# A change to a kernel

A Trainium2 kernel in Tile. Each change is traced through the code before it is run; then its result is given, and at the end why.

## The inputs

From the reference program:

~~~python
D_MODEL = 1024
BATCH = 1
SEQ = 256
DEPTH = 2
HEAD_DIM = 64
ATT_HEADS = D_MODEL // 128
ATT_WIDTH = ATT_HEADS * HEAD_DIM
DILATED_CONFIGS = ((128, 1), (512, 4), (2048, 16))
BLOCK = 128
ROPE_THETA = 10000.0
RWKV_HEAD = 64
RWKV_HEADS = D_MODEL // 128
RWKV_WIDTH = RWKV_HEADS * RWKV_HEAD
DECAY_LORA = 64
AAA_LORA = 64
GATE_LORA = 128
RWKV_COLS = 3 * RWKV_WIDTH + DECAY_LORA + AAA_LORA + GATE_LORA
GMLP_CHUNK = 128
GMLP_GROUPS = 8
GMLP_WIDTH = D_MODEL // 2
GMLP_GROUP_DIM = GMLP_WIDTH // GMLP_GROUPS
N_BRANCH = 3
IN_COLS = 3 * ATT_WIDTH + RWKV_COLS + 2 * GMLP_WIDTH + N_BRANCH * D_MODEL
D_FF = 2816
CONV_WIDTH = 3
RMS_EPS = 1e-6
LN_EPS = 1e-5
GN_EPS = 64e-5
kernel_name = 'hybrid_gated_parallel_mixer_block'
~~~

The reference program's inputs, by name, type and shape:

~~~text
x: float32 [1, 256, 1024]
c: float32 [1, 1024]
w_ada: float32 [2, 1024, 6144]
b_ada: float32 [2, 6144]
norm_mix: float32 [2, 1024]
w_in: float32 [2, 1024, 7424]
rwkv_mu: float32 [2, 1792]
rwkv_w0: float32 [2, 512]
rwkv_w_up: float32 [2, 64, 512]
rwkv_a0: float32 [2, 512]
rwkv_a_up: float32 [2, 64, 512]
rwkv_g_up: float32 [2, 128, 512]
rwkv_k_k: float32 [2, 512]
rwkv_k_a: float32 [2, 512]
rwkv_r_k: float32 [2, 8, 64]
rwkv_gn_w: float32 [2, 512]
rwkv_gn_b: float32 [2, 512]
gmlp_ln_g: float32 [2, 512]
gmlp_ln_b: float32 [2, 512]
gmlp_w_s: float32 [2, 8, 128, 128]
gmlp_b_s: float32 [2, 8, 128]
w_branch: float32 [2, 3, 512, 1024]
w_out: float32 [2, 1024, 1024]
norm_ffn: float32 [2, 1024]
ffn_w_up: float32 [2, 1024, 5632]
ffn_conv_w: float32 [2, 3, 2816]
ffn_conv_b: float32 [2, 2816]
ffn_w_down: float32 [2, 2816, 1024]
norm_final: float32 [1024]
~~~

## The kernel

This version passes the check below. Parts that the changes do not touch are left out, as marked.

~~~python
import heapq
import math
from contextlib import ExitStack
import numpy as np
import concourse.bass as bass
import concourse.tile as tile
from concourse import mybir
from concourse._compat import with_exitstack
F32 = mybir.dt.float32
F32R = mybir.dt.float32r
I32 = mybir.dt.int32
AF = mybir.ActivationFunctionType
OP = mybir.AluOpType
AX = mybir.AxisListType
D = 1024
S = 256
L = 2
KT = D // 128
DFF = 2816
FT = DFF // 128
RMS_EPS = 1e-6
LN_EPS = 1e-5
GN_EPS = 64e-5
KAPPA = math.exp(-0.5)
C = 64
NCH = S // C
# ... lines 27 to 29 left out
VCOL = {}
_o = 0
for _n, _w in (("nm", 8), ("nf", 8), ("bada", 48), ("mu", 14), ("w0", 4), ("a0", 4), ("kk", 4), ("ka", 4),
               ("rk", 4), ("gnw", 4), ("gnb", 4), ("cw", 66), ("cb", 22)):
    VCOL[_n] = _o
    _o += _w
VL = _o
VN = VL * L + 8 + 130
CCOL = {}
_o = 0
for _n, _w in (("ropec", 256), ("ropes", 256), ("abias", 384), ("mdiag", 64), ("moff", 64), ("mlow", 64),
               ("mincl", 64), ("reset", 512), ("bones", 128), ("hind", 2), ("tril", 128), ("bsel", 64)):
    CCOL[_n] = _o
    _o += _w
CN = _o
NCHUNK = 72
AHEAD = 2
ADA_AT = [3 + 5 * _i // 2 for _i in range(12)] + [39 + 3 * _i // 2 for _i in range(20)] + [76 + 8 * _i for _i in range(8)]
ADA = []
for _l in range(L):
    for _a in (0, 3):
        ADA += [((_l, _a + 1, _j), (_l, _a, _j)) for _j in range(8)]
        ADA += [((_l, _a + 2, 2 * _j), (_l, _a + 2, 2 * _j + 1)) for _j in range(4)]
H = (slice(0, 64), slice(64, 128))
class Op:
    __slots__ = ("eng", "cost", "emit", "deps", "raw", "succ", "cp", "ready", "end", "left", "w", "i")
class Plan:
    LAT = {("ACT", "DVE"): 0.135, ("ACT", "PE"): 0.27, ("ACT", "POOL"): 0.17, ("DVE", "ACT"): 0.13,
# ... lines 58 to 60 left out
    DMA_LAT = 0.95
    DMA_ISSUE = 1.1
    DMA_BW = 360e3
    def lat(self, a, b, raw=True):
        if a.eng == b.eng:
            return self.LAT[a.eng, a.eng] if raw else 0.0
        return self.DMA_LAT if a.eng == "SP" else self.LAT.get((a.eng, b.eng), 0.13)
    def __init__(self, nc):
        self.nc = nc
        self.ops = []
        self.hist = {}
        self.free = {}
        self.last_main = None
        self.weight = 1.0
    @staticmethod
    def region(ap):
        st, n = ap.ap[0]
        name = ap.tensor.name
        if st == 0:
            return name, (0, 1 << 30, 0, 1 << 30)
        p0, f0 = divmod(ap.offset, st)
        f1 = f0 + 1 + sum(a * (b - 1) for a, b in ap.ap[1:])
        return name, (p0, p0 + n, f0, f1)
    def regions(self, aps, whole):
        r = []
        for a in aps:
            if a is None:
                continue
            n, g = self.region(a)
            if whole(n):
                g = (0, 1 << 30, 0, 1 << 30)
            r.append((n, g))
        return r
    def add(self, eng, cost, emit, outs, ins, main=False, after=None):
        o = Op()
        o.eng, o.cost, o.emit, o.w = eng, cost, emit, self.weight
        o.deps, o.succ, o.cp, o.ready, o.end, o.left = set(), [], 0.0, 0.0, None, 0
        if after is not None:
            o.deps.add(after)
        o.raw = set()
        o.i = len(self.ops)
        whole = lambda n: n.startswith(("bk", "sc"))
        rd = [x for x in self.regions(ins, whole) if x[0] in self.known]
        wr = [x for x in self.regions(outs, whole) if x[0] in self.known]
        def hit(a, b):
            return a[0] < b[1] and b[0] < a[1] and a[2] < b[3] and b[2] < a[3]
        def covers(a, b):
            return a[0] <= b[0] and a[1] >= b[1] and a[2] <= b[2] and a[3] >= b[3]
        for n, g in rd:
            for h in self.hist.get(n, ()):
                if h[2] and hit(g, h[0]):
                    o.deps.add(h[1])
                    o.raw.add(h[1])
        for n, g in wr:
            hs = self.hist.get(n, [])
            keep = []
            for h in hs:
                if hit(g, h[0]):
                    if h[1] is not o:
                        o.deps.add(h[1])
                    if covers(g, h[0]) and not (self.dense.get(n) and False):
                        if self.full(n, outs, g):
                            continue
                keep.append(h)
            self.hist[n] = keep
        for n, g in rd:
            self.hist.setdefault(n, []).append((g, o, False))
        for n, g in wr:
            self.hist.setdefault(n, []).append((g, o, True))
        if main:
            if self.last_main is not None:
                o.deps.add(self.last_main)
            self.last_main = o
        self.ops.append(o)
        return o
    known = None
    dense = {}
    def full(self, name, outs, g):
        for a in outs:
            if a is not None and a.tensor.name == name:
                n = 1
                for _, b in a.ap[1:]:
                    n *= b
                if (g[3] - g[2]) == n or g[1] == 1 << 30:
                    return True
        return False
    def flush(self):
# ... lines 148 to 163 left out
        def push(o):
            heapq.heappush(wait.setdefault(o.eng, []), (o.ready, o.i, o))
        for o in ops:
            if not o.left:
                push(o)
        n = len(ops)
        while n:
# ... lines 171 to 193 left out
            if e == "SP":
                self.free[e] = st + 0.5
                d = max(self.free.get("dma", 0.0), st + self.DMA_ISSUE) + o.cost
                self.free["dma"] = d
                o.end = d
            else:
                self.free[e] = o.end = st + o.cost
            n -= 1
            for s in o.succ:
                s.ready = max(s.ready, o.end + self.lat(o, s, o in s.raw))
                s.left -= 1
                if not s.left:
                    push(s)
        self.ops = []
def _n(ap):
    n = 1
    for _, b in ap.ap[1:]:
        n *= b
    return n
def _psum(*aps):
    return any(a.tensor.name.startswith("bk") for a in aps)
@with_exitstack
def decoder(ctx: ExitStack, tc: tile.TileContext, xT, crow_d, cst_d, vec_d, wada, stream, small, lnrow, bsrow, out):
    nc = tc.nc
    P = Plan(nc)
    known = P.known = set()
    pers = ctx.enter_context(tc.tile_pool(name="pers", bufs=1))
    psum = ctx.enter_context(tc.tile_pool(name="psum", bufs=1, space=bass.MemoryType.PSUM))
    dram = ctx.enter_context(tc.tile_pool(name="dram", bufs=1, space=bass.MemoryType.DRAM))
    ctx.enter_context(tc.manual_schedule())
    def new(pool, shape, name, dt=F32):
        t = pool.tile(list(shape), dt, name=name, tag=name, bufs=1)
        known.add(t.tensor.name)
        return t
    def pe(mms, main=False):
        cost, outs, ins = 0.0, [], []
        for m in mms:
            o, a, b = m[0], m[1], m[2]
            if len(m) == 3:
                cost += 0.112
            else:
                cost += max((_n(b) / 2400 + 0.0015) * (1 if a.dtype == F32R else 4), 0.107 if a.dtype == F32R else 0.16)
            outs.append(o)
            ins += [a, b]
        def emit():
            for m in mms:
                if len(m) == 3:
                    nc.tensor.transpose(m[0], m[1], m[2])
                else:
                    nc.tensor.matmul(m[0], m[1], m[2], start=m[3], stop=m[4], skip_group_check=len(m) > 5)
        P.add("PE", cost, emit, outs, ins, main)
    def act(o, a, f, scale=1.0, bias=0.0, accum=None):
        sa, ba = not isinstance(scale, float), not isinstance(bias, float)
        cost = 0.1 + _n(a) / 1200 + (0.19 if sa or ba else 0) + (0.2 if accum is not None else 0)
        def emit():
            k = {}
            if scale != 1.0 if not sa else True:
                k["scale"] = scale
            if ba:
                k["bias"] = bias
            if accum is not None:
                k["accum_out"] = accum
            nc.scalar.activation(o, a, f, **k)
        P.add("ACT", cost, emit, [o, accum], [a, scale if sa else None, bias if ba else None])
    def acopy(o, a):
        P.add("ACT", 0.1 + _n(a) / 1200, lambda: nc.scalar.copy(o, a), [o], [a])
    def vcopy(o, a):
        c = 0.07 + _n(a) / (960 if _psum(o, a) else 1920)
        P.add("DVE", c, lambda: nc.vector.tensor_copy(o, a), [o], [a])
    def tt(o, a, b, op, eng="DVE"):
        e = nc.vector if eng == "DVE" else nc.gpsimd
        c = 0.07 + _n(a) / 960 if eng == "DVE" else 0.15 + _n(a) / 470
        P.add(eng, c, lambda: e.tensor_tensor(o, a, b, op=op), [o], [a, b])
    def mul(o, a, b, eng="DVE"):
        tt(o, a, b, OP.mult, eng)
    def add(o, a, b, eng="DVE"):
        tt(o, a, b, OP.add, eng)
    def sub(o, a, b, eng="DVE"):
        tt(o, a, b, OP.subtract, eng)
    def ts(o, a, s1, s2, op0, op1=None):
        c = 0.07 + _n(a) / (960 if _psum(o, a) else 1920)
        ins = [a] + [x for x in (s1, s2) if x is not None and not isinstance(x, (int, float))]
        def emit():
            if op1 is None:
                nc.vector.tensor_scalar(o, a, s1, None, op0=op0)
            else:
                nc.vector.tensor_scalar(o, a, s1, s2, op0=op0, op1=op1)
        P.add("DVE", c, emit, [o], ins)
    def stt(o, a, s, b, op0, op1, accum=None):
        c = 0.13 + _n(a) / 960
        ins = [a, b] + ([] if isinstance(s, (int, float)) else [s])
        k = {} if accum is None else {"accum_out": accum}
        P.add("DVE", c, lambda: nc.vector.scalar_tensor_tensor(o, a, s, b, op0=op0, op1=op1, **k), [o, accum], ins)
    def red(o, a, op, negate=False):
        P.add("DVE", 0.07 + _n(a) / 960,
              lambda: nc.vector.tensor_reduce(o, a, axis=AX.X, op=op, negate=negate), [o], [a])
    def scan(o, a, b):
        P.add("DVE", 0.07 + 2 * _n(a) / 960,
              lambda: nc.vector.tensor_tensor_scan(o, a, b, 0.0, op0=OP.mult, op1=OP.add), [o], [a, b])
    def dma(o, a, after=None):
        size = 4 * math.prod(o.shape)
        return P.add("SP", size / P.DMA_BW, lambda: nc.sync.dma_start(o, a), [o], [a], after=after)
    def memset(o, v, eng="DVE"):
        e = nc.vector if eng == "DVE" else nc.gpsimd
        P.add(eng, 0.1 + _n(o) / 960, lambda: e.memset(o, v), [o], [])
    cst = new(pers, (128, CN), "cst")
    vec = new(pers, (128, VN), "vec")
    x = new(pers, (128, KT, S), "x")
    crow = new(pers, (128, D), "crow")
    dv = new(pers, (128, L, 42), "dv")
    mod = new(pers, (128, L, 48), "mod")
    acol = new(pers, (128, 8), "acol")
    B2 = new(pers, (128, KT, 2), "B2", F32R)
    wb = new(pers, (128, 4), "wb")
    rS = new(pers, (128, S), "rS")
    amod = new(pers, (128, L, 16), "amod")
    hhi = new(pers, (128, KT, S), "hhi", F32R)
    hlo = new(pers, (128, KT, S), "hlo", F32R)
    raws0 = [new(pers, (128, 2048), f"raw{i}") for i in range(2)]
    raws = [raws0]
    whis = [new(pers, (128, 1024), f"whi{i}", F32R) for i in range(4)]
    wlos = [new(pers, (128, 1024), f"wlo{i}", F32R) for i in range(4)]
    bdX = new(pers, (128, 8, 128), "bdX")
    bdU = new(pers, (128, 8, 128), "bdU")
    bdV = new(pers, (128, 8, 128), "bdV")
    bdA = new(pers, (128, 8, 128), "bdA")
    bdAT = new(pers, (128, 8, 128), "bdAT")
    bdVA = new(pers, (128, 8, 128), "bdVA")
# ... lines 322 to 329 left out
    count = {}
    def ring(key, lst):
        i = count.get(key, 0)
        count[key] = i + 1
        return lst[i % len(lst)]
    def bank(tag="rk"):
        return ring(tag, banks[tag])
    def cc(n, w, o=0):
        a = CCOL[n] + o
        return cst[:, a:a + w]
    ident = vec[:, VN - 128:VN]
    bones = cc("bones", 128)
    one = vec[:, VN - 130:VN - 129]
    def vv(l, n, i=0, w=1):
        a = l * VL + VCOL[n] + i
        return vec[:, a:a + w]
    nfin = vec[:, L * VL:L * VL + 8]
    def v3(ap, n=2):
        return ap.rearrange("p (n t) -> p n t", n=n)
    def ada_col(l, seg, j, w, eng):
        i = count["col"] = (count.get("col", 0) + 1) % 8
        col = acol[:, i:i + 1]
        if eng == "DVE":
            stt(w, w, 1.0, crow, OP.mult, OP.mult, col)
        else:
            mul(w, w, crow, "POOL")
            act(w, w, AF.Copy, accum=col)
        if seg in (1, 4):
            a = (0 if seg == 1 else 8) + j
            stt(amod[:, l, a:a + 1], col, dv[:, l, 26 + a:27 + a], vv(l, "nm" if seg == 1 else "nf", j),
                OP.add, OP.mult)
        else:
            a = seg * 8 + j
            add(mod[:, l, a:a + 1], col, vv(l, "bada", a))
    def ada_piece():
        i = pos["ada"]
        pos["ada"] += 1
        raw = ring("raw", raws[0])
        dma(raw, wada[i])
        for n, c in enumerate(ADA[i]):
            ada_col(*c, raw[:, n * 1024:(n + 1) * 1024], "POOL")
    pos = {"load": 0, "ada": 8}
    loaded = []
    lds = []
    def load():
        for _ in range(ADA_AT.count(pos["load"])):
            ada_piece()
        raw = ring("raw", raws[0])
        lds.append(dma(raw, stream[pos["load"]]))
        pos["load"] += 1
        halves = []
        for h in range(2):
            hi, lo = ring("whi", whis), ring("wlo", wlos)
            src = raw[:, h * 1024:(h + 1) * 1024]
            acopy(hi, src)
            sub(lo, src, hi.bitcast(F32))
            halves.append((hi, lo))
        loaded.append(halves)
    def chunk():
        if not loaded:
            load()
        return loaded.pop(0)
    def mm3(ps, wh, wl, xh, xl, first, last):
        return [(ps, wh, xh, first, False), (ps, wh, xl, False, False), (ps, wl, xh, False, last)]
    def mm3t(ps, xh, xl, wh, wl, first, last):
        return [(ps, xh, wh, first, False), (ps, xh, wl, False, False), (ps, xl, wh, False, last)]
    def hk(k):
        return hhi[:, k, :], hlo[:, k, :]
    def gemm2(tag="mm", src=hk, pb=None):
        hv = chunk()
        ps = bank(tag)
        for n in range(2):
            wh, wl = hv[n]
            for k0 in range(0, KT, 2):
                g = []
                for k in (k0, k0 + 1):
                    wk = (wh[:, k * 128:(k + 1) * 128], wl[:, k * 128:(k + 1) * 128])
                    g += mm3(ps[:, n * 256:(n + 1) * 256], *wk, *src(k), k == 0, k == KT - 1)
                    if pb is not None:
                        g += [(pb[:, 2 * n:2 * n + 2], w, B2[:, k, :], n == 0 and k == 0 and i == 0,
                               n == 1 and k == KT - 1 and i == 1, 1) for i, w in enumerate(wk)]
                pe(g, True)
        return ps
    def gemm_side(m):
        hvs = [chunk() for _ in range(m)]
        pss = [bank("mm") for _ in range(m)]
        for k in range(KT):
            for hv, ps in zip(hvs, pss):
                g = []
                for n, (wh, wl) in enumerate(hv):
                    o = slice(k * 128, (k + 1) * 128)
                    g += [x + (1,) for x in mm3(ps[:, n * 256:(n + 1) * 256], wh[:, o], wl[:, o], *hk(k),
                                                k == 0 and n == 0, k == KT - 1 and n == 1)]
                pe(g, True)
        return pss
    def gemm_tok(rh, rl):
        pss = [bank("mm") for _ in range(2)]
        for c in range(2):
            hv = chunk()
            for k4 in range(4):
                for t in range(2):
                    wh, wl = hv[k4 // 2]
                    o = (k4 % 2) * 512
                    k = c * 4 + k4
                    pe(mm3t(pss[t], rh[:, k, t * 128:(t + 1) * 128], rl[:, k, t * 128:(t + 1) * 128],
                            wh[:, o:o + 512], wl[:, o:o + 512], k == 0, k == KT - 1), True)
        return pss
    def rsqrt(xc, y, t):
        ts(t.bitcast(I32), xc.bitcast(I32), 1, None, OP.logical_shift_right)
        ts(y.bitcast(I32), t.bitcast(I32), -1.0, 1597463007.0, OP.mult, OP.add)
        for _ in range(3):
            mul(t, y, y)
            stt(t, t, -0.5, xc, OP.mult, OP.mult)
            stt(y, t, 1.5, y, OP.add, OP.mult)
    def cols(w):
        r = ring("rs", rsy)
        return r[:, 0, 0:w], r[:, 1, 0:w], r[:, 2, 0:w]
    def rstd(sqs):
        ps = bank("at")
        for j in range(4):
            sq = ring("sq", sqs)
            for n in range(2):
                act(sq[:, n, :], x[:, 2 * j + n, :], AF.Square)
            if j < 3:
                add(sq[:, 0, :], sq[:, 0, :], sq[:, 1, :])
            for n in range(1 if j < 3 else 2):
                pe([(ps[:, t:t + 1], sq[:, n, t * 128:(t + 1) * 128], one, j == 0 and t == 0, n == 1 and t == 1, 1)
                    for t in range(2)])
        xc, y, t_ = cols(2)
        ts(xc, ps[:, 0:2], 1.0 / D, RMS_EPS, OP.mult, OP.add)
        rsqrt(xc, y, t_)
        pr = bank("at")
        pe([(pr[:, t * 128:(t + 1) * 128], y[:, t:t + 1].to_broadcast([128, 128]), ident) for t in range(2)])
        acopy(rS, pr[:, 0:S])
    def norm_h(l, which, tmp):
        A = amod[:, l, which * 8:which * 8 + 8]
        B = mod[:, l, which * 24:which * 24 + 8]
        for k in range(KT):
            v = ring("nv", tmp)
            stt(v, x[:, k, :], A[:, k:k + 1], rS, OP.mult, OP.mult)
            act(hhi[:, k, :], v, AF.Identity, bias=B[:, k:k + 1])
            stt(hlo[:, k, :], v, B[:, k:k + 1], hhi[:, k, :].bitcast(F32), OP.add, OP.subtract)
    def ahead(l, which, xk, sqs, tmp):
        A = amod[:, l, which * 8:which * 8 + 8]
        B = mod[:, l, which * 24:which * 24 + 8]
        acopy(B2[:, :, 0], B)
        sub(B2[:, :, 1], B, B2[:, :, 0].bitcast(F32))
        for k in range(KT):
            xh, xl = xk(k)
            act(xh, x[:, k, :], AF.Copy, scale=A[:, k:k + 1])
            stt(xl, x[:, k, :], A[:, k:k + 1], xh.bitcast(F32), OP.mult, OP.subtract)
        rstd(sqs)
        r = []
        for _ in range(AHEAD):
            pb = bank("at")
            r.append((gemm2("mm", xk, pb), pb))
        norm_h(l, which, tmp)
        return r
    def finish(p, pb, o):
        red(wb[:, 0:2], pb[:, 0:4].rearrange("p (n i) -> p n i", n=2), OP.add)
        o3 = v3(o)
        mul(o3, v3(p), rS[:, None, :].to_broadcast([128, 2, S]))
        for n in range(2):
            ts(o3[:, n, :], o3[:, n, :], wb[:, n:n + 1], None, OP.add)
        return o
    def head_rsqrt(sq, scale, eps, op1, rb):
        ps = bank()
        pe([(ps[:, (i * 2 + t) * 2:(i * 2 + t) * 2 + 2], sq[:, i, t * 128:(t + 1) * 128], cc("hind", 2), True, True)
            for i in range(2) for t in range(2)])
        xc, y, t_ = cols(8)
        ts(xc, ps[:, 0:8], scale, eps, OP.mult, op1)
        rsqrt(xc, y, t_)
        rb = rb.rearrange("p n (q a b) -> p (n q) a b", q=2, a=2)
        vcopy(rb.rearrange("p q a b -> p (q a) b"), y[:, :, None].to_broadcast([128, 8, 64]))
        pr = bank()
        pe([(pr[:, q * 128:(q + 1) * 128], rb[:, q].rearrange("p a b -> p (a b)"), ident) for q in range(4)])
        return pr
    def shift_z(l, ps, z, cl):
        for i, m in enumerate(cl):
            p = ps[:, i * S:(i + 1) * S]
            act(z[:, i, :], p, AF.Identity, scale=dv[:, l, m:m + 1])
            stt(z[:, i, 1:], p[:, :S - 1], vv(l, "mu", m), z[:, i, 1:], OP.mult, OP.add)
    def r8(t):
        return t.rearrange("p n (c t) -> p (n c) t", t=C)
    def rwkv_half(l, hf, W, lora, th, xa, sg, yhi, ylo, pk=None):
        n0 = 2 * hf
        zk, zr, zv, sig, aa, cs = W["zk"], W["zr"], W["zv"], W["sig"], W["aa"], W["cs"]
        gt, Dx, kkn, ka, tq = W["gt"], W["Dx"], W["kkn"], W["ka"], W["tt"]
        PB, VK = W["PB"], W["VK"]
        def bnc(rng, i):
            return rng[:, i * S:(i + 1) * S]
        def u8(ps):
            return ps.rearrange("p (u t) -> p u t", u=8)
        def prod(lhs, rhs, w=64):
            ps = bank()
            pe([(ps[:, i * w:(i + 1) * w], a, b, True, True) for i, (a, b) in enumerate(zip(lhs, rhs))])
            return ps.rearrange("p (u t) -> p u t", t=w)
        def units(t):
            return [t[:, u] for u in range(8)]
        def bc(m, n, p=slice(0, 128)):
            return m[p][:, None, :].to_broadcast([p.stop - p.start, n, m.shape[-1]])
        def bd(dst, src, h):
            (acopy if h == 0 else vcopy)(dst[H[h], :, H[h]], src[H[h]])
        shift_z(l, gemm2() if pk is None else pk, zk, (4 + n0, 5 + n0))
        pw = bank()
        pe([(bnc(pw, i), lora[0:64, (n0 + i) * 128:(n0 + i + 1) * 128], th[0:64, :], True, True) for i in range(2)])
# ... lines 536 to 547 left out
        Ei = sig
        act(Ei, cs, AF.Exp, scale=KAPPA)
        for i in range(2):
            act(tq[:, i, :], zk[:, i, :], AF.Square, scale=vv(l, "kk", n0 + i))
        pk = head_rsqrt(tq, 1.0, 1e-24, OP.max, gt)
        for i in range(2):
            stt(kkn[:, i, :], zk[:, i, :], vv(l, "kk", n0 + i), bnc(pk, i), OP.mult, OP.mult)
        mul(ka, kkn, aa)
        for i in range(2):
            ts(aa[:, i, :], aa[:, i, :], vv(l, "ka", n0 + i), dv[:, l, 22 + n0 + i:23 + n0 + i], OP.mult, OP.add)
        mul(zk, zk, aa)
        stt(ka, ka, -1.0, Ei, OP.mult, OP.mult)
        mul(r8(kkn), r8(kkn), Dx[:, :, 0:64])
        A, bt, kt, R = r8(kkn), r8(ka), r8(zk), r8(zr)
        ud = r8(W["cs"])
        for h in range(2):
            bd(bdA, A, h)
        pN = prod(units(bdA), units(bt))
        mul(ud, pN, bc(cc("mdiag", 64), 8))
        for h in H:
            mul(bdU[h, :, h], pN[h], bc(cc("moff", 64), 8, h))
        ud16, blk, Tb, stp, Tc = W["ud16"], W["blk"], W["Tb"], W["stp"], W["Tc"]
        red(ud16, ud.rearrange("p u (b t) -> p u t b", b=4), OP.add)
        sa, sb = ring("sa", scrA), ring("sb", scrB)
        dma(sa.rearrange("u g (t s) -> (g t) u s", t=16), ud16)
        dma(blk, sa.rearrange("u g w -> (u g) w"))
        blk3 = blk.rearrange("p (t s) -> p t s", t=16)
        T = Tb[:, 0].rearrange("p (a b) -> p a b", a=16)
        memset(Tb[:, 0], 0.0)
        memset(Tb[:, 0, 0:256:17], 1.0)
        for i in range(15):
# ... lines 579 to 582 left out
            add(T[:, i + 1:16, 0:w], T[:, i + 1:16, 0:w], o)
        vcopy(Tb[:, 1].rearrange("p (a b) -> p a b", a=16), T.rearrange("p a b -> p b a"))
        dma(sb.rearrange("v u g w -> (u g) v w"), Tb)
        shift_z(l, gemm2(), zr, (n0, n0 + 1))
        for i in range(2):
            stt(tq[:, i, :], zr[:, i, :], vv(l, "rk", n0 + i), zk[:, i, :], OP.mult, OP.mult)
        mul(zk, zk, Ei)
        mul(R, R, Dx[:, :, 1:65])
        pV = prod(units(bdA), units(kt))
        for h in H:
            mul(bdVA[h, :, h], pV[h], bc(cc("mlow", 64), 8, h))
        for src, dst in ((bt, PB), (kt, VK)):
            for h in range(2):
                bd(bdX, src, h)
            pP = prod(units(bdX), units(R))
            mul(dst[:, :, 0, :], pP, bc(cc("mincl", 64), 8))
        shift_z(l, gemm2(), zv, (8 + n0, 9 + n0))
        pg = bank()
        pe([(bnc(pg, i), lora[:, 512 + (n0 + i) * 128:512 + (n0 + i + 1) * 128], sg, True, True) for i in range(2)])
        acopy(gt, v3(pg))
        for src, dst in ((W["kkn"], lambda h, c2: bdAT[h, c2::2, h]), (zv, lambda h, c2: bdV[h, c2::2, h]),
                         (ka, lambda h, c2: PB[h, c2::2, 1, :]), (zk, lambda h, c2: VK[h, c2::2, 1, :])):
            pT = bank()
            pe([(pT[:, q * 128:(q + 1) * 128], src[:, q // 2, (q % 2) * 128:(q % 2 + 1) * 128], ident)
                for q in range(4)])
            pT4 = pT.rearrange("p (q w) -> p q w", q=4)
            for hi_, h in enumerate(H):
                for c2 in range(2):
                    (acopy if hi_ == 0 else vcopy)(dst(h, c2), pT4[H[c2], :, h])
        pb = bank()
        pe([(bnc(pb, i), bones, tq[:, i, :], True, True) for i in range(2)])
        mul(zv, v3(pb), zv)
        for i in range(2):
            stt(zv[:, i, :], zv[:, i, :], vv(l, "gnb", n0 + i), gt[:, i, :], OP.add, OP.mult)
            act(gt[:, i, :], gt[:, i, :], AF.Copy, scale=vv(l, "gnw", n0 + i))
        Td, TdT = W["sig"], W["tt"]
        for v, t in ((1, TdT), (0, Td)):
# ... lines 620 to 627 left out
        X = Td
        for it in range(3):
            pX = prod(units(bdX), units(X))
            if it < 2:
                X = r8(W[("cs", "kkn")[it]])
# ... lines 633 to 636 left out
        for n in range(2):
            us = slice(n * 4, n * 4 + 4)
            WZ = W[("tt", "cs")[n]].rearrange("p n (u t) -> p (n u) t", t=128)
# ... lines 640 to 662 left out
        yT = W["aa"]
        py = bank()
        for u in range(8):
            n, c = divmod(u, 4)
            o = py[:, u * 64:(u + 1) * 64]
            pe([(o, bdV[:, u, :], VK[:, u, 0, :], True, c == 0)]
               + ([(o, bdS[:, c - 1, n], R[:, u], False, True)] if c else []))
        acopy(yT, v3(py))
        pm = bank()
        pe([(bnc(pm, i), bones, yT[:, i, :], True, True) for i in range(2)])
        stt(yT, v3(pm), -1.0 / 64, yT, OP.mult, OP.add)
        act(tq, yT, AF.Square)
        pv = head_rsqrt(tq, 1.0 / 64, GN_EPS, OP.add, W["kkn"])
        mul(yT, yT, gt)
        mul(yT, yT, v3(pv))
        add(yT, yT, zv)
        acopy(yhi[:, n0:n0 + 2, :], yT)
        sub(ylo[:, n0:n0 + 2, :], yT, yhi[:, n0:n0 + 2, :].bitcast(F32))
    def gmlp(l, W, late, yhi, ylo):
        ws = W["m0"].rearrange("p (g i) -> p g i", g=8)
# ... lines 683 to 685 left out
        dma(ln, bass.AP(tensor=lnrow.tensor, offset=lnrow.offset + l * 1024, ap=[[0, 128], [512, 2], [1, 512]]),
            after=late)
# ... lines 688 to 696 left out
        st = W["gst"]
# ... lines 698 to 719 left out
    def attention(l, W, yhi, ylo):
# ... lines 721 to 724 left out
        for dst in (q, k):
# ... lines 726 to 740 left out
        for n in range(4):
            T2 = []
            for hs in H:
# ... lines 744 to 759 left out
                T = ring("s2", s2)[:, 0:384]
# ... lines 761 to 763 left out
            for h2, hs in enumerate(H):
                T = T2[h2]
# ... lines 766 to 800 left out
    def setup(W):
        dma(vec, vec_d)
        dma(crow, bass.AP(tensor=crow_d.tensor, offset=crow_d.offset, ap=[[0, 128], [1, D]]))
        for j in range(4):
            dma(x[:, 2 * j:2 * j + 2, :], xT[:, 2 * j:2 * j + 2, :])
        tmp = W["m3"]
        act(tmp, crow, AF.Tanh, scale=0.5)
        ts(tmp, tmp, 1.0, 0.5, OP.add, OP.mult)
        mul(crow, tmp, crow)
        for l in range(L):
            ts(dv[:, l, 0:14], vv(l, "mu", 0, 14), -1.0, 1.0, OP.mult, OP.add)
            ts(dv[:, l, 14:22], vv(l, "w0", 0, 8), 0.5, None, OP.mult)
            ts(dv[:, l, 22:26], vv(l, "ka", 0, 4), -1.0, 1.0, OP.mult, OP.add)
            ts(dv[:, l, 26:34], vv(l, "bada", 8, 8), 1.0, None, OP.add)
            ts(dv[:, l, 34:42], vv(l, "bada", 32, 8), 1.0, None, OP.add)
        for t in (bdX, bdU, bdV, bdA, bdAT, bdVA):
            memset(t, 0.0, "POOL")
        rstd(W["sq"])
        bufs = [W[f"m{i}"] for i in range(4)] + [W[n].rearrange("p a b c -> p (a b c)") for n in ("VK", "PB")]
        for i in range(8):
            for n, c in enumerate(ADA[i]):
                w = ring("first", bufs)
                o = dma(w, wada[i][:, n * 1024:(n + 1) * 1024])
                ada_col(*c, w, "DVE" if n == 0 else "POOL")
        norm_h(0, 0, nv(W))
        return o
    def nv(W):
        return [g[:, n, :] for g in W["gate"] for n in range(2)]
    head = None
    for l in range(L):
        with ExitStack() as lx:
            mix = lx.enter_context(tc.tile_pool(name="mix", bufs=1, reuse_waits="tile"))
            W = {}
            for n in ("zk", "zr", "zv", "sig", "aa", "cs", "gt", "kkn", "ka", "tt"):
                W[n] = new(mix, (128, 2, S), n)
            W["Dx"] = new(mix, (128, 8, 65), "Dx")
            W["PB"] = new(mix, (128, 8, 2, 64), "PB")
            W["VK"] = new(mix, (128, 8, 2, 64), "VK")
            W["sq"] = [new(mix, (128, 2, S), f"sq{i}") for i in range(2)]
            W["ud16"] = new(mix, (128, 8, 16), "ud16")
            W["blk"] = new(mix, (64, 256), "blk")
            W["Tb"] = new(mix, (64, 2, 256), "Tb")
            W["stp"] = new(mix, (64, 64), "stp")
            W["Tc"] = new(mix, (128, 2, 8, 16), "Tc")
            W["bdS"] = new(mix, (128, NCH - 1, 2, 128), "bdS")
            for i in range(4):
                W[f"m{i}"] = new(mix, (128, 1024), f"m{i}")
            W["s2"] = [new(mix, (128, 512), f"s2{i}") for i in range(2)]
            W["gst"] = new(mix, (128, 2, 4), "gst")
            W["ast"] = [new(mix, (128, 6), f"ast{i}") for i in range(3)]
            W["gate"] = [new(mix, (128, 2, S), f"gate{i}") for i in range(4)]
            lora = new(mix, (128, 1024), "lora")
            zx = new(mix, (128, 2, S), "zx")
            yr = [new(mix, (128, 4, S), n, F32R) for n in ("yrh", "yrl")]
            yg = [new(mix, (128, 4, S), n, F32R) for n in ("ygh", "ygl")]
            if l == 0:
                o = setup(W)
                pm, pk = gemm_side(2)
                dma(cst, cst_d, after=o)
                late = dma(lora, small[l, :, 0:1024], after=o)
            else:
                gs = [g.rearrange("p n t -> p (n t)") for g in W["gate"]]
                pm, pk = [finish(p, pb, gs[i]) if p is not None else None for i, (p, pb) in enumerate(head)]
                late = dma(lora, small[l, :, 0:1024])
            shift_z(l, pm, zx, (12, 13))
            th = zx[:, 0, :]
            act(th[0:64, :], zx[0:64, 0, :], AF.Tanh)
            sg = zx[:, 1, :]
            act(sg, zx[:, 1, :], AF.Tanh, scale=0.5)
            ts(sg, sg, 0.5, 0.5, OP.mult, OP.add)
            merged = x
# ... lines 872 to 885 left out
            for j in range(4):
                ps = gemm2()
                for n in range(2):
                    kk = 2 * j + n
                    stt(x[:, kk, :], ps[:, n * S:(n + 1) * S], mod[:, l, 16 + kk:17 + kk], x[:, kk, :],
                        OP.mult, OP.add)
            yk = lambda k: ((yr if k < 4 else yg)[0][:, k % 4, :], (yr if k < 4 else yg)[1][:, k % 4, :])
            head = ahead(l, 1, yk, W["sq"], nv(W))
            for _ in range(2):
                load()
            P.flush()
        with ExitStack() as lx:
            ffn = lx.enter_context(tc.tile_pool(name="ffn", bufs=1, reuse_waits="tile"))
            dhi = new(ffn, (128, FT, S), "dhi", F32R)
            dlo = new(ffn, (128, FT, S), "dlo", F32R)
            t0s = [new(ffn, (128, S), f"t0{i}") for i in range(4)]
            fp = [new(ffn, (128, 2 * S), f"fp{i}") for i in range(2)]
            fq = [new(ffn, (128, 2, S), f"fq{i}") for i in range(2)]
            raws[0] = raws0 + [new(ffn, (128, 2048), f"rawf{i}") for i in range(2)]
            xah = new(ffn, (128, KT, S), "xah", F32R)
            xal = new(ffn, (128, KT, S), "xal", F32R)
            for j in range(FT):
                ps = finish(*head[j], fp[j % 2]) if j < AHEAD else gemm2("ff")
                a = ps[:, 0:S]
                t0 = ring("t0", t0s)
                act(t0, a, AF.Identity, scale=vv(l, "cw", 44 + j), bias=vv(l, "cb", j))
                stt(t0[:, 1:], a[:, :S - 1], vv(l, "cw", 22 + j), t0[:, 1:], OP.mult, OP.add)
                stt(t0[:, 2:], a[:, :S - 2], vv(l, "cw", j), t0[:, 2:], OP.mult, OP.add)
                act(t0, t0, AF.Gelu_apprx_tanh)
                mul(t0, t0, ps[:, S:2 * S])
                acopy(dhi[:, j, :], t0)
# ... lines 917 to 939 left out
    fin = ctx.enter_context(tc.tile_pool(name="fin", bufs=1, reuse_waits="tile"))
# ... lines 941 to 951 left out
    def put(n, a):
        cst[:, CCOL[n]:CCOL[n] + a.shape[1]] = a
# ... lines 954 to 958 left out
    def cnt(qs, ks):
        d = qs[:, None] - ks[None, :]
        c = ((d >= 0) & (d <= 128)).astype(np.int64)
        c = c + ((d >= 0) & (d % 4 == 0) & (d // 4 <= 128)) + ((d >= 0) & (d % 16 == 0) & (d // 16 <= 128))
        return np.where(c > 0, np.log(np.maximum(c, 1)), -1e30).astype(f)
# ... lines 964 to 977 left out
def _cols(w, c0, c1=None):
    def one(c):
        return w[:, c:c + 128].reshape(KT, 128, 128).transpose(1, 0, 2)
    c1 = c0 + 128 if c1 is None else c1
    return np.stack([one(c0), one(c1)], axis=1).reshape(128, 2048)
def _tok(w, c0, h):
    return w[h * 512:(h + 1) * 512, c0:c0 + 512].reshape(4, 128, 512).transpose(1, 0, 2).reshape(128, 2048)
def _layer_stream(w_in, w_branch, w_out, w_up, w_down):
    r = [_cols(w_in, I0 + 1536)]
    def rw(hf):
        for base in (512, 0, 1024):
            r.append(_cols(w_in, I0 + base + hf * 256))
    def gate(i, j):
        r.append(_cols(w_in, I2 + i * D + j * 256))
    def proj(i, d):
        r.append(w_branch[i][:, d * 512:(d + 1) * 512].reshape(4, 128, 4, 128).transpose(1, 2, 0, 3)
                 .reshape(128, 2048))
    def br(i):
        for d in range(2):
            gate(i, 2 * d)
            gate(i, 2 * d + 1)
            proj(i, d)
# ... lines 1000 to 1028 left out
        def put(n, a):
            a = np.asarray(a).reshape(-1, 128).T
            o = l * VL + VCOL[n]
            vec[:, o:o + a.shape[1]] = a
# ... lines 1033 to 1046 left out
    stream = np.empty((L * NCHUNK, 128, 2048), f)
# ... lines 1048 to 1061 left out
def kernel(**inputs):
# ... lines 1063 to 1067 left out
    for n, t in a.items():
        arrays[f"in_{n}_dram"] = t
        args.append(nc.dram_tensor(f"in_{n}_dram", t.shape, mybir.dt.from_np(t.dtype), kind="ExternalInput").ap())
    args.append(nc.dram_tensor("out_0_dram", (128, KT, S), F32, kind="ExternalOutput").ap())
# ... lines 1072 to 1077 left out
~~~

## The check

Each version is built for the chip and then run in the instruction-level simulator with its race detector on. The run must end, and the outputs must be finite and agree with the reference within bounds. A version can fail by a data race, a semaphore race, a deadlock, NaN or inf, wrong values, a read of memory that it has not written, or a refusal by the build. The simulator fills memory that was never written with NaN and refuses most reads of bytes that still belong to an earlier tile. Tile gives a tile its slot at its first write; tiles of one tag take their slots in the order in which the code first writes them, while other ready work may be reordered; a deadlock over slots is found when the kernel is built.

## Change 1, to the kernel above

~~~diff
--- before.py
+++ after.py
@@ -44,7 +44,7 @@
 CN = _o
 NCHUNK = 72
 AHEAD = 2
-ADA_AT = [3 + 5 * _i // 2 for _i in range(12)] + [39 + 3 * _i // 2 for _i in range(20)] + [76 + 8 * _i for _i in range(8)]
+ADA_AT = [5 + 5 * _i // 2 for _i in range(12)] + [39 + 3 * _i // 2 for _i in range(20)] + [76 + 8 * _i for _i in range(8)]
 ADA = []
 for _l in range(L):
     for _a in (0, 3):
@@ -71,6 +71,7 @@
         self.hist = {}
         self.free = {}
         self.last_main = None
+        self.ticks = {}
         self.weight = 1.0
     @staticmethod
     def region(ap):
@@ -81,6 +82,18 @@
         p0, f0 = divmod(ap.offset, st)
         f1 = f0 + 1 + sum(a * (b - 1) for a, b in ap.ap[1:])
         return name, (p0, p0 + n, f0, f1)
+    TICK = 10.24 / 3
+    def stream(self, t, cost):
+        while True:
+            k = int(t / self.TICK + 1e-9)
+            rate = 1.0 if self.ticks.get(k - 1, 0.0) >= 1.275 else 0.5
+            end = (k + 1) * self.TICK
+            if t + cost / rate <= end:
+                self.ticks[k] = self.ticks.get(k, 0.0) + cost
+                return t + cost / rate
+            self.ticks[k] = self.ticks.get(k, 0.0) + (end - t) * rate
+            cost -= (end - t) * rate
+            t = end
     def regions(self, aps, whole):
         r = []
         for a in aps:
@@ -196,6 +209,8 @@
                 d = max(self.free.get("dma", 0.0), st + self.DMA_ISSUE) + o.cost
                 self.free["dma"] = d
                 o.end = d
+            elif e == "PE":
+                self.free[e] = o.end = self.stream(st, o.cost)
             else:
                 self.free[e] = o.end = st + o.cost
             n -= 1
@@ -232,7 +247,7 @@
             if len(m) == 3:
                 cost += 0.112
             else:
-                cost += max((_n(b) / 2400 + 0.0015) * (1 if a.dtype == F32R else 4), 0.107 if a.dtype == F32R else 0.16)
+                cost += max((_n(b) / 2400 + 0.0015) * (1 if a.dtype == F32R else 4), 0.107 if a.dtype == F32R else 0.214)
             outs.append(o)
             ins += [a, b]
         def emit():
@@ -293,9 +308,9 @@
     def dma(o, a, after=None):
         size = 4 * math.prod(o.shape)
         return P.add("SP", size / P.DMA_BW, lambda: nc.sync.dma_start(o, a), [o], [a], after=after)
-    def memset(o, v, eng="DVE"):
+    def memset(o, v, eng="DVE", after=None):
         e = nc.vector if eng == "DVE" else nc.gpsimd
-        P.add(eng, 0.1 + _n(o) / 960, lambda: e.memset(o, v), [o], [])
+        P.add(eng, 0.1 + _n(o) / 960, lambda: e.memset(o, v), [o], [], after=after)
     cst = new(pers, (128, CN), "cst")
     vec = new(pers, (128, VN), "vec")
     x = new(pers, (128, KT, S), "x")
@@ -303,7 +318,6 @@
     dv = new(pers, (128, L, 42), "dv")
     mod = new(pers, (128, L, 48), "mod")
     acol = new(pers, (128, 8), "acol")
-    B2 = new(pers, (128, KT, 2), "B2", F32R)
     wb = new(pers, (128, 4), "wb")
     rS = new(pers, (128, S), "rS")
     amod = new(pers, (128, L, 16), "amod")
@@ -371,11 +385,12 @@
     pos = {"load": 0, "ada": 8}
     loaded = []
     lds = []
+    hold = [None]
     def load():
         for _ in range(ADA_AT.count(pos["load"])):
             ada_piece()
         raw = ring("raw", raws[0])
-        lds.append(dma(raw, stream[pos["load"]]))
+        lds.append(dma(raw, stream[pos["load"]], after=hold[0] if pos["load"] == 2 else None))
         pos["load"] += 1
         halves = []
         for h in range(2):
@@ -395,7 +410,7 @@
         return [(ps, xh, wh, first, False), (ps, xh, wl, False, False), (ps, xl, wh, False, last)]
     def hk(k):
         return hhi[:, k, :], hlo[:, k, :]
-    def gemm2(tag="mm", src=hk, pb=None):
+    def gemm2(tag="mm"):
         hv = chunk()
         ps = bank(tag)
         for n in range(2):
@@ -403,13 +418,24 @@
             for k0 in range(0, KT, 2):
                 g = []
                 for k in (k0, k0 + 1):
-                    wk = (wh[:, k * 128:(k + 1) * 128], wl[:, k * 128:(k + 1) * 128])
-                    g += mm3(ps[:, n * 256:(n + 1) * 256], *wk, *src(k), k == 0, k == KT - 1)
-                    if pb is not None:
-                        g += [(pb[:, 2 * n:2 * n + 2], w, B2[:, k, :], n == 0 and k == 0 and i == 0,
-                               n == 1 and k == KT - 1 and i == 1, 1) for i, w in enumerate(wk)]
+                    g += mm3(ps[:, n * 256:(n + 1) * 256], wh[:, k * 128:(k + 1) * 128],
+                             wl[:, k * 128:(k + 1) * 128], *hk(k), k == 0, k == KT - 1)
                 pe(g, True)
         return ps
+    def gemm_ahead(src):
+        hv = chunk()
+        pss = [bank("ff") for _ in range(2)]
+        for (wh, wl), ps in zip(hv, pss):
+            for k0 in range(0, KT, 2):
+                g = []
+                for k in (k0, k0 + 1):
+                    h, lo = src(k)
+                    o = slice(k * 128, (k + 1) * 128)
+                    g += [(ps[:, 0:S + 2], wh[:, o], h, k == 0, False),
+                          (ps[:, 0:S + 2], wl[:, o], h, False, False),
+                          (ps[:, 0:S], wh[:, o], lo, False, k == KT - 1)]
+                pe(g, True)
+        return pss
     def gemm_side(m):
         hvs = [chunk() for _ in range(m)]
         pss = [bank("mm") for _ in range(m)]
@@ -446,15 +472,17 @@
         return r[:, 0, 0:w], r[:, 1, 0:w], r[:, 2, 0:w]
     def rstd(sqs):
         ps = bank("at")
-        for j in range(4):
-            sq = ring("sq", sqs)
-            for n in range(2):
-                act(sq[:, n, :], x[:, 2 * j + n, :], AF.Square)
-            if j < 3:
-                add(sq[:, 0, :], sq[:, 0, :], sq[:, 1, :])
-            for n in range(1 if j < 3 else 2):
-                pe([(ps[:, t:t + 1], sq[:, n, t * 128:(t + 1) * 128], one, j == 0 and t == 0, n == 1 and t == 1, 1)
-                    for t in range(2)])
+        s0, s1 = [ring("sq", sqs) for _ in range(2)]
+        tiles = [s0[:, 0, :], s0[:, 1, :], s1[:, 0, :], s1[:, 1, :]]
+        for k in range(KT):
+            sq = tiles[1 + k % 3] if k else tiles[0]
+            act(sq, x[:, k, :], AF.Square)
+            if 0 < k < KT - 2:
+                add(tiles[0], tiles[0], sq, "POOL")
+            if k >= KT - 3:
+                sq = tiles[0] if k == KT - 3 else sq
+                pe([(ps[:, t:t + 1], sq[:, t * 128:(t + 1) * 128], one, k == KT - 3 and t == 0,
+                     k == KT - 1 and t == 1, 1) for t in range(2)])
         xc, y, t_ = cols(2)
         ts(xc, ps[:, 0:2], 1.0 / D, RMS_EPS, OP.mult, OP.add)
         rsqrt(xc, y, t_)
@@ -472,25 +500,23 @@
     def ahead(l, which, xk, sqs, tmp):
         A = amod[:, l, which * 8:which * 8 + 8]
         B = mod[:, l, which * 24:which * 24 + 8]
-        acopy(B2[:, :, 0], B)
-        sub(B2[:, :, 1], B, B2[:, :, 0].bitcast(F32))
         for k in range(KT):
             xh, xl = xk(k)
-            act(xh, x[:, k, :], AF.Copy, scale=A[:, k:k + 1])
-            stt(xl, x[:, k, :], A[:, k:k + 1], xh.bitcast(F32), OP.mult, OP.subtract)
+            act(xh[:, S:S + 1], B[:, k:k + 1], AF.Copy)
+            sub(xh[:, S + 1:S + 2], B[:, k:k + 1], xh[:, S:S + 1].bitcast(F32))
+            act(xh[:, 0:S], x[:, k, :], AF.Copy, scale=A[:, k:k + 1])
+            stt(xl, x[:, k, :], A[:, k:k + 1], xh[:, 0:S].bitcast(F32), OP.mult, OP.subtract)
         rstd(sqs)
-        r = []
-        for _ in range(AHEAD):
-            pb = bank("at")
-            r.append((gemm2("mm", xk, pb), pb))
+        r = [gemm_ahead(xk) for _ in range(AHEAD)]
         norm_h(l, which, tmp)
         return r
-    def finish(p, pb, o):
-        red(wb[:, 0:2], pb[:, 0:4].rearrange("p (n i) -> p n i", n=2), OP.add)
-        o3 = v3(o)
-        mul(o3, v3(p), rS[:, None, :].to_broadcast([128, 2, S]))
-        for n in range(2):
-            ts(o3[:, n, :], o3[:, n, :], wb[:, n:n + 1], None, OP.add)
+    def finish(pss, o):
+        for n, p in enumerate(pss):
+            on = o[:, n * S:(n + 1) * S]
+            w = wb[:, n:n + 1]
+            red(w, p[:, S:S + 2], OP.add)
+            mul(on, p[:, 0:S], rS)
+            ts(on, on, w, None, OP.add)
         return o
     def head_rsqrt(sq, scale, eps, op1, rb):
         ps = bank()
@@ -514,7 +540,9 @@
     def rwkv_half(l, hf, W, lora, th, xa, sg, yhi, ylo, pk=None):
         n0 = 2 * hf
         zk, zr, zv, sig, aa, cs = W["zk"], W["zr"], W["zv"], W["sig"], W["aa"], W["cs"]
-        gt, Dx, kkn, ka, tq = W["gt"], W["Dx"], W["kkn"], W["ka"], W["tt"]
+        gt, Dx, kkn, tq = W["gt"], W["Dx"], W["kkn"], W["tt"]
+        BK = W["BK"]
+        ka = BK[:, :, 0, :]
         PB, VK = W["PB"], W["VK"]
         def bnc(rng, i):
             return rng[:, i * S:(i + 1) * S]
@@ -524,6 +552,12 @@
             ps = bank()
             pe([(ps[:, i * w:(i + 1) * w], a, b, True, True) for i, (a, b) in enumerate(zip(lhs, rhs))])
             return ps.rearrange("p (u t) -> p u t", t=w)
+        def prod2(lhs, rhs):
+            r = []
+            for n in range(2):
+                us = slice(n * 4, n * 4 + 4)
+                r.append((us, prod(lhs[us], rhs[us], 128)))
+            return r
         def units(t):
             return [t[:, u] for u in range(8)]
         def bc(m, n, p=slice(0, 128)):
@@ -552,20 +586,24 @@
         pk = head_rsqrt(tq, 1.0, 1e-24, OP.max, gt)
         for i in range(2):
             stt(kkn[:, i, :], zk[:, i, :], vv(l, "kk", n0 + i), bnc(pk, i), OP.mult, OP.mult)
-        mul(ka, kkn, aa)
+        mul(ka, r8(kkn), r8(aa))
         for i in range(2):
             ts(aa[:, i, :], aa[:, i, :], vv(l, "ka", n0 + i), dv[:, l, 22 + n0 + i:23 + n0 + i], OP.mult, OP.add)
         mul(zk, zk, aa)
-        stt(ka, ka, -1.0, Ei, OP.mult, OP.mult)
+        stt(ka, ka, -1.0, r8(Ei), OP.mult, OP.mult)
         mul(r8(kkn), r8(kkn), Dx[:, :, 0:64])
-        A, bt, kt, R = r8(kkn), r8(ka), r8(zk), r8(zr)
+        A, bt, kt, R = r8(kkn), ka, BK[:, :, 1, :], r8(zr)
+        mul(kt, r8(zk), r8(Ei))
         ud = r8(W["cs"])
         for h in range(2):
             bd(bdA, A, h)
-        pN = prod(units(bdA), units(bt))
-        mul(ud, pN, bc(cc("mdiag", 64), 8))
-        for h in H:
-            mul(bdU[h, :, h], pN[h], bc(cc("moff", 64), 8, h))
+        pN = prod2(units(bdA), [BK[:, u].rearrange("p a b -> p (a b)") for u in range(8)])
+        for us, p in pN:
+            mul(ud[:, us], p[:, :, 0:64], bc(cc("mdiag", 64), 4))
+        for us, p in pN:
+            for h in H:
+                mul(bdU[h, us, h], p[h, :, 0:64], bc(cc("moff", 64), 4, h))
+                mul(bdVA[h, us, h], p[h, :, 64:128], bc(cc("mlow", 64), 4, h))
         ud16, blk, Tb, stp, Tc = W["ud16"], W["blk"], W["Tb"], W["stp"], W["Tc"]
         red(ud16, ud.rearrange("p u (b t) -> p u t b", b=4), OP.add)
         sa, sb = ring("sa", scrA), ring("sb", scrB)
@@ -586,11 +624,7 @@
         shift_z(l, gemm2(), zr, (n0, n0 + 1))
         for i in range(2):
             stt(tq[:, i, :], zr[:, i, :], vv(l, "rk", n0 + i), zk[:, i, :], OP.mult, OP.mult)
-        mul(zk, zk, Ei)
         mul(R, R, Dx[:, :, 1:65])
-        pV = prod(units(bdA), units(kt))
-        for h in H:
-            mul(bdVA[h, :, h], pV[h], bc(cc("mlow", 64), 8, h))
         for src, dst in ((bt, PB), (kt, VK)):
             for h in range(2):
                 bd(bdX, src, h)
@@ -600,15 +634,24 @@
         pg = bank()
         pe([(bnc(pg, i), lora[:, 512 + (n0 + i) * 128:512 + (n0 + i + 1) * 128], sg, True, True) for i in range(2)])
         acopy(gt, v3(pg))
-        for src, dst in ((W["kkn"], lambda h, c2: bdAT[h, c2::2, h]), (zv, lambda h, c2: bdV[h, c2::2, h]),
-                         (ka, lambda h, c2: PB[h, c2::2, 1, :]), (zk, lambda h, c2: VK[h, c2::2, 1, :])):
+        def turn(src):
             pT = bank()
-            pe([(pT[:, q * 128:(q + 1) * 128], src[:, q // 2, (q % 2) * 128:(q % 2 + 1) * 128], ident)
-                for q in range(4)])
-            pT4 = pT.rearrange("p (q w) -> p q w", q=4)
+            pe([(pT[:, q * 128:(q + 1) * 128], src[:, 2 * q:2 * q + 2, :], ident) for q in range(4)])
+            return pT.rearrange("p (q h i) -> p q h i", q=4, h=2)
+        for src, dst in ((A, lambda h, c2: bdAT[h, c2::2, h]), (bt, lambda h, c2: PB[h, c2::2, 1, :]),
+                         (kt, lambda h, c2: VK[h, c2::2, 1, :])):
+            pT = turn(src)
             for hi_, h in enumerate(H):
                 for c2 in range(2):
-                    (acopy if hi_ == 0 else vcopy)(dst(h, c2), pT4[H[c2], :, h])
+                    (acopy if hi_ == 0 else vcopy)(dst(h, c2), pT[H[c2], :, hi_, :])
+        pT = turn(r8(zv))
+        vm = W["vm"]
+        red(vm, pT, OP.add)
+        ts(vm, vm, 1.0 / 64, None, OP.mult)
+        for hi_, h in enumerate(H):
+            for c2 in range(2):
+                sub(bdV[h, c2::2, h], pT[H[c2], :, hi_, :],
+                    vm[H[c2], :, hi_:hi_ + 1].to_broadcast([64, 4, 64]))
         pb = bank()
         pe([(bnc(pb, i), bones, tq[:, i, :], True, True) for i in range(2)])
         mul(zv, v3(pb), zv)
@@ -668,10 +711,7 @@
             pe([(o, bdV[:, u, :], VK[:, u, 0, :], True, c == 0)]
                + ([(o, bdS[:, c - 1, n], R[:, u], False, True)] if c else []))
         acopy(yT, v3(py))
-        pm = bank()
-        pe([(bnc(pm, i), bones, yT[:, i, :], True, True) for i in range(2)])
-        stt(yT, v3(pm), -1.0 / 64, yT, OP.mult, OP.add)
-        act(tq, yT, AF.Square)
+        act(tq, v3(py), AF.Square)
         pv = head_rsqrt(tq, 1.0 / 64, GN_EPS, OP.add, W["kkn"])
         mul(yT, yT, gt)
         mul(yT, yT, v3(pv))
@@ -813,15 +853,15 @@
             ts(dv[:, l, 22:26], vv(l, "ka", 0, 4), -1.0, 1.0, OP.mult, OP.add)
             ts(dv[:, l, 26:34], vv(l, "bada", 8, 8), 1.0, None, OP.add)
             ts(dv[:, l, 34:42], vv(l, "bada", 32, 8), 1.0, None, OP.add)
-        for t in (bdX, bdU, bdV, bdA, bdAT, bdVA):
-            memset(t, 0.0, "POOL")
         rstd(W["sq"])
         bufs = [W[f"m{i}"] for i in range(4)] + [W[n].rearrange("p a b c -> p (a b c)") for n in ("VK", "PB")]
         for i in range(8):
             for n, c in enumerate(ADA[i]):
                 w = ring("first", bufs)
                 o = dma(w, wada[i][:, n * 1024:(n + 1) * 1024])
-                ada_col(*c, w, "DVE" if n == 0 else "POOL")
+                ada_col(*c, w, "DVE" if n == 0 or i in (3, 5, 7) else "POOL")
+        for t in (bdX, bdU, bdV, bdA, bdAT, bdVA):
+            memset(t, 0.0, "POOL", o)
         norm_h(0, 0, nv(W))
         return o
     def nv(W):
@@ -831,9 +871,11 @@
         with ExitStack() as lx:
             mix = lx.enter_context(tc.tile_pool(name="mix", bufs=1, reuse_waits="tile"))
             W = {}
-            for n in ("zk", "zr", "zv", "sig", "aa", "cs", "gt", "kkn", "ka", "tt"):
+            for n in ("zk", "zr", "zv", "sig", "aa", "cs", "gt", "kkn", "tt"):
                 W[n] = new(mix, (128, 2, S), n)
             W["Dx"] = new(mix, (128, 8, 65), "Dx")
+            W["BK"] = new(mix, (128, 8, 2, 64), "BK")
+            W["vm"] = new(mix, (128, 4, 2), "vm")
             W["PB"] = new(mix, (128, 8, 2, 64), "PB")
             W["VK"] = new(mix, (128, 8, 2, 64), "VK")
             W["sq"] = [new(mix, (128, 2, S), f"sq{i}") for i in range(2)]
@@ -851,16 +893,17 @@
             W["gate"] = [new(mix, (128, 2, S), f"gate{i}") for i in range(4)]
             lora = new(mix, (128, 1024), "lora")
             zx = new(mix, (128, 2, S), "zx")
-            yr = [new(mix, (128, 4, S), n, F32R) for n in ("yrh", "yrl")]
-            yg = [new(mix, (128, 4, S), n, F32R) for n in ("ygh", "ygl")]
+            yrw = [new(mix, (128, 4, w), n, F32R) for n, w in (("yrh", S + 2), ("yrl", S))]
+            ygw = [new(mix, (128, 4, w), n, F32R) for n, w in (("ygh", S + 2), ("ygl", S))]
+            yr, yg = [[t[:, :, 0:S] for t in y] for y in (yrw, ygw)]
             if l == 0:
-                o = setup(W)
+                o = hold[0] = setup(W)
                 pm, pk = gemm_side(2)
                 dma(cst, cst_d, after=o)
                 late = dma(lora, small[l, :, 0:1024], after=o)
             else:
                 gs = [g.rearrange("p n t -> p (n t)") for g in W["gate"]]
-                pm, pk = [finish(p, pb, gs[i]) if p is not None else None for i, (p, pb) in enumerate(head)]
+                pm, pk = [finish(p, gs[i]) for i, p in enumerate(head)]
                 late = dma(lora, small[l, :, 0:1024])
             shift_z(l, pm, zx, (12, 13))
             th = zx[:, 0, :]
@@ -889,7 +932,7 @@
                     kk = 2 * j + n
                     stt(x[:, kk, :], ps[:, n * S:(n + 1) * S], mod[:, l, 16 + kk:17 + kk], x[:, kk, :],
                         OP.mult, OP.add)
-            yk = lambda k: ((yr if k < 4 else yg)[0][:, k % 4, :], (yr if k < 4 else yg)[1][:, k % 4, :])
+            yk = lambda k: ((yrw if k < 4 else ygw)[0][:, k % 4, :], (yr if k < 4 else yg)[1][:, k % 4, :])
             head = ahead(l, 1, yk, W["sq"], nv(W))
             for _ in range(2):
                 load()
@@ -902,10 +945,10 @@
             fp = [new(ffn, (128, 2 * S), f"fp{i}") for i in range(2)]
             fq = [new(ffn, (128, 2, S), f"fq{i}") for i in range(2)]
             raws[0] = raws0 + [new(ffn, (128, 2048), f"rawf{i}") for i in range(2)]
-            xah = new(ffn, (128, KT, S), "xah", F32R)
+            xah = new(ffn, (128, KT, S + 2), "xah", F32R)
             xal = new(ffn, (128, KT, S), "xal", F32R)
             for j in range(FT):
-                ps = finish(*head[j], fp[j % 2]) if j < AHEAD else gemm2("ff")
+                ps = finish(head[j], fp[j % 2]) if j < AHEAD else gemm2("ff")
                 a = ps[:, 0:S]
                 t0 = ring("t0", t0s)
                 act(t0, a, AF.Identity, scale=vv(l, "cw", 44 + j), bias=vv(l, "cb", j))
~~~

### Trace

**1. Hunks, in order.**
- `ADA_AT`: the first twelve triggers move from 3+ to 5+.
- `Plan`: `ticks`, `TICK` and `stream` are added; the PE end time and one PE cost change.
- `memset` gains `after`. `B2` (64 B) is removed. `hold` gates stream load 2.
- `gemm2` loses `src`/`pb`. `gemm_ahead` takes two "ff" banks and writes columns 0:258.
- `rstd` uses four half tiles and POOL adds. `ahead` and `finish` use columns S:S+2.
- `rwkv_half`: `ka` becomes `BK[:, :, 0, :]`, `kt` becomes `BK[:, :, 1, :]`. `prod2`, `turn` and `vm` are new, and the group-norm mean block is removed.
- `setup`: the memsets move after the ADA loads, and more columns run on DVE.
- `mix`: `ka` goes, `BK` and `vm` arrive, `yrh`/`ygh` widen to 258, and so does `xah` in `ffn`.

**2. ADA timing.** The triggers are 5, 7, 10, ..., 32: still twelve, and 12+20+8 = 40 pieces, with 8 in `setup` for 48. Pieces 8 to 11 give segment 2, at loads 5, 7, 10 and 12. Pieces 12 to 19 give segments 4 and 3, the last at load 32. The FFN takes 22 up chunks, and 2816 x 1024 down weights fill 11, so the mixer has 39 (0 to 38). The output projection is 35 to 38 and `ahead` follows it. Every `mod`/`amod` column is added before its reader.

**3. Scheduler model.** Can `stream` loop for ever? At `t = end`, `int(t / TICK + 1e-9)` gives k+1, so each trip consumes positive cost. The method name does not shadow the decoder argument. `hold[0] = setup(W)` precedes `gemm_side(2)`, which takes loads 0 and 1. Load 2 follows in the same flush, so its `after` op is earlier and live; no cycle forms. The memsets name the last setup DMA, defined by then, and precede all bd writes in program order.

**4. `rstd`.** k=0 squares into tile 0. k=1..7 use tiles 2, 3, 1, 2, 3, 1, 2. The adds at k=1..5 gather x0..x5 in tile 0. PE reads tile 0 at k=5, tile 1 at k=6, tile 2 at k=7, so all eight squares count once. Start is set only at k=5, t=0; column 1 finds its bit cleared and overwrites, as the Trainium skill's PSUM page describes for disjoint columns in one bank. The POOL operands are SBUF. With two tiles in `sqs` nothing aliases; the final norm's list is left out.

**5. `ahead` and `gemm_ahead`.** Who writes columns 256 and 257? `act(xh[:, S:S+1], B[:, k:k+1], AF.Copy)` and the following `sub` write them for every k, as F32R. `yk` hands out `yrw`/`ygw`, which are 258 wide; the selector for `xah` is left out. The first matmul starts 0:258, the second accumulates 0:258, the third adds `lo` to 0:256. Columns 256 and 257 thus hold (wh+wl)·Bhi and (wh+wl)·Blo. The output is 258 fp32, under 512. The stop sits on a matmul covering only 0:256. The Trainium skill's PSUM page says `last_mm` has no observable effect on hardware, so values hold; whether a group check objects is not shown.

**6. Banks of the head.** Two calls take four "ff" banks, held until `finish`. In the FFN, `finish` for j=0 and 1 is added before `gemm2("ff")` at j=2. At layer 1 both are finished before the first `shift_z`. This needs at least four banks in "ff"; the list is left out.

**7. `finish`.** `red` sums two columns into `wb[:, n:n+1]`, `mul` has one PSUM input and `rS`, and `ts` adds the bias. `gs[i]` and `fp` are 512 wide. The formula p·rS + W·B is unchanged.

**8. `BK` and `prod2`.** `ka` is kkn·aa, then -ka·Ei. `kt` is zk·Ei after zk·aa, with `Ei` still in `sig`. Leaving `zk` unscaled suits `tq`, which previously read it before the scaling. For n=0, units 0..3 write 4 x 128 = 512 columns; n=1 does units 4..7. Columns 0:64 give the old `pN`, 64:128 the old `pV`. Masks have shape [64,4,64] for each h. `bdVA` is written earlier, but after the previous half's readers in program order. Whether left-out lines use the old `ka` form or `zk` is not visible.

**9. `turn`.** q=0 takes units 0, 1 and q=3 takes 6, 7, the same 128 tokens as before. For `BK` the input is [128,2,64] with a unit stride of 128, which cannot be flattened. Is that legal for PE? The Trainium skill's SBUF page takes partitions from dim 0 and every later dim as an element step, so hardware can express it. A shape assertion in the builder remains possible.

**10. Centred v.** `red(vm, pT)` maps [128,4,2,64] to [128,4,2], then scales by 1/64. The `sub` inputs both start at H[c2], one PSUM and one SBUF, and the output at h moves partitions as `vcopy` did. The recurrence is linear in v per value channel, and so is `py`; centring `bdV` zeroes the mean of y. The removed mean block is therefore redundant. `mul(zv, v3(pb), zv)` still uses uncentred `zv`, as the bonus requires. `act(tq, v3(py), AF.Square)` reads PSUM that is fully written.

**11. Space.** The visible persistent tiles sum to 114,368 B. The mix tiles: 18,432 + 2,080 + 4,096 + 32 + 8,192 + 4,096 + 512 + 1,024 + 2,048 + 256 + 1,024 + 3,072 + 16,384 + 4,096 + 104 + 8,192 + 4,096 + 2,048 + 16,448 = 96,232 B. Together 210,600 B, against about 208 KiB: about 2,200 B remain. Padding takes about 100 B. The left-out `rsy` ring needs at least 96 B per entry, so it likely fits. The FFN pool sums to about 90,176 B and is smaller.

**12. Weighing.** No printed line yields a race or a wrong value. The riskiest new access is the matmul read of columns 256:258, closed by the `act`/`sub` pair in `ahead`. Residual risks are a refusal over the strided transpose input, the narrower stop or tight SBUF, then an "ff" ring below four banks. The forecast is a pass.

Verdict before the run: it passes the check (chance of passing: 77 in 100).

### Result

The version was refused by the build.

~~~text
AssertionError: matmul: the stationary operand (lhsT) lowers to [[1024, 128], [128, 2], [1, 64]], which must be a [K, M] pattern with exactly one free dimension (got 3 dims including the partition dim); slice or rearrange lhsT so its free dims merge (the compiler back end: "RHS AP can only have one free dimension")
  line 1116, in kernel: decoder(tc, *args)
  line 939, in decoder: P.flush()
  line 206, in flush: o.emit()
  line 256, in emit: nc.tensor.transpose(m[0], m[1], m[2])
~~~

## Trying a fix

Step 9 found it: `turn` hands `bt` or `kt` to the transpose as `src[:, 2 * q:2 * q + 2, :]`, printed as [[1024, 128], [128, 2], [1, 64]]. Pairing both halves of one unit instead gives 128 adjacent elements and keeps `prod2` whole.

~~~diff
--- before.py
+++ after.py
@@ -637,12 +637,17 @@
         def turn(src):
             pT = bank()
-            pe([(pT[:, q * 128:(q + 1) * 128], src[:, 2 * q:2 * q + 2, :], ident) for q in range(4)])
+            pe([(pT[:, q * 128:(q + 1) * 128], src[:, 2 * q:2 * q + 2, :].rearrange("p u t -> p (u t)"), ident)
+                for q in range(4)])
             return pT.rearrange("p (q h i) -> p q h i", q=4, h=2)
-        for src, dst in ((A, lambda h, c2: bdAT[h, c2::2, h]), (bt, lambda h, c2: PB[h, c2::2, 1, :]),
-                         (kt, lambda h, c2: VK[h, c2::2, 1, :])):
-            pT = turn(src)
+        pT = turn(A)
+        for hi_, h in enumerate(H):
+            for c2 in range(2):
+                (acopy if hi_ == 0 else vcopy)(bdAT[h, c2::2, h], pT[H[c2], :, hi_, :])
+        for n in range(2):
+            us = slice(n * 4, n * 4 + 4)
+            pT = turn(BK[:, us].rearrange("p u a t -> p (u a) t"))
             for hi_, h in enumerate(H):
-                for c2 in range(2):
-                    (acopy if hi_ == 0 else vcopy)(dst(h, c2), pT[H[c2], :, hi_, :])
+                for c2, dst in enumerate((PB, VK)):
+                    (acopy if hi_ == 0 else vcopy)(dst[h, us, 1, :], pT[H[c2], :, hi_, :])
         pT = turn(r8(zv))
         vm = W["vm"]
~~~

Each stationary input is now a contiguous [128, 128] slice. For `BK`, PSUM partitions 0:64 hold `bt` and 64:128 hold `kt` of one unit, so the copies into `PB` and `VK` keep their values and count, and no tile grows. `A` and `zv` are flattened too. The narrower stop in `gemm_ahead`, the "ff" ring and left-out readers of the old `ka` may still hide a second fault, but a pass is likelier. Chance of passing: 77 in 100.

The patched version passed the check.

The run confirms that the refusal is gone and the check passes; the patched version was not run on a chip. The patch cures the fault for the check and takes back nothing of the interleaved `BK` or `prod2`. Each group of four transposes on `BK` now reads both `bt` and `kt`, so the copies into `PB` now also wait for transposes that read `kt`. The flattening of `A` and `zv` was not run alone, so its need is not proven.

## Why change 1 failed

The deciding rule, one free dimension for `lhsT`, comes from the message: `nc.tensor.transpose` makes its second argument the stationary operand. Before the change, that argument was `src[:, q // 2, (q % 2) * 128:(q % 2 + 1) * 128]`, taken from a dense (128, 2, S) tile, so each transpose read a single run.

On a chip. The build refuses this version, so no program exists and nothing reaches a chip.

The trace in hindsight. Step 9 reached the place and set down the right shape, "[128,2,64] with a unit stride of 128, which cannot be flattened", then answered from the general operand rule: "so hardware can express it". It let what compute operands allow in general stand for a stationary operand, and left the assertion as "possible". Step 12 kept it as a residual risk under a forecast of a pass, and named the read of columns 256:258 as the riskiest new access.

The printed code gave a warning. `head_rsqrt` flattens its transpose input with `rb[:, q].rearrange("p a b -> p (a b)")`, and printed stationary slices such as `bdV[:, u, :]` and `wh[:, o]` have one free dimension. Among the printed stationary operands, only the slices of the new interleaved `BK` planes could not be merged.

The byte sums of step 11 recount correctly (114,368, 96,232 and 90,176), and the patch leaves every tile as it was. The narrower stop of step 5 and the four "ff" banks of step 6 are also in the patched version, which passed.

To carry over. When a change gives `lhsT` (outside `perf_mode=DoubleRow`), or the input of a TensorE transpose, a new access pattern, such as a plane of a tile that interleaves two tensors, compute the lowered steps: the free dimensions must merge into one. What compute operands allow in general does not show that the stationary side accepts two free dimensions.
